# A change to a kernel

A Trainium2 kernel in Tile for eight cores. Each change is traced through the code before it is run; then its result is given, and at the end why.

## The inputs

From the reference program:

~~~python
D_MODEL = 1024
BATCH = 1
SEQ = 2048
DEPTH = 1
N_MIXERS = 2
N_LRU = (DEPTH + N_MIXERS - 1) // N_MIXERS
N_SSD = DEPTH // N_MIXERS
CONV_W = 4
EPS = 1e-6
LRU_WIDTH = D_MODEL
LRU_HEADS = 8
LRU_BLOCK = LRU_WIDTH // LRU_HEADS
LRU_C = 8.0
SSD_D_INNER = 2 * D_MODEL
SSD_HEAD_DIM = 64
SSD_HEADS = SSD_D_INNER // SSD_HEAD_DIM
SSD_GROUPS = 4
SSD_HPG = SSD_HEADS // SSD_GROUPS
SSD_STATE = 128
SSD_CHUNK = 128
SSD_CONV_DIM = SSD_D_INNER + 2 * SSD_GROUPS * SSD_STATE
SSD_IN_DIM = SSD_D_INNER + SSD_CONV_DIM + SSD_HEADS
N_EXPERTS = 16
N_EXPERT_GROUPS = 4
EXPERTS_PER_GROUP = N_EXPERTS // N_EXPERT_GROUPS
TOP_K = 2
D_EXPERT = D_MODEL // 4
kernel_name = "hybrid_rglru_ssd_grouped_moe_adaln"
~~~

The reference program's inputs, by name, type and shape, before any split over the cores:

~~~text
x: bfloat16 [1, 2048, 1024]
c: bfloat16 [1, 1024]
ada_w: bfloat16 [1, 1024, 6144]
ada_b: bfloat16 [1, 6144]
norm1_g: bfloat16 [1, 1024]
norm2_g: bfloat16 [1, 1024]
lru_w_in: bfloat16 [1, 1024, 2048]
lru_conv_w: bfloat16 [1, 4, 1024]
lru_conv_b: bfloat16 [1, 1024]
lru_wa: bfloat16 [1, 8, 128, 128]
lru_ba: bfloat16 [1, 1024]
lru_wx: bfloat16 [1, 8, 128, 128]
lru_bx: bfloat16 [1, 1024]
lru_lambda: bfloat16 [1, 1024]
lru_w_out: bfloat16 [1, 1024, 1024]
ssd_w_in: bfloat16 [0, 1024, 5152]
ssd_conv_w: bfloat16 [0, 4, 3072]
ssd_conv_b: bfloat16 [0, 3072]
ssd_dt_bias: bfloat16 [0, 32]
ssd_a_log: bfloat16 [0, 32]
ssd_d: bfloat16 [0, 32]
ssd_norm_g: bfloat16 [0, 2048]
ssd_w_out: bfloat16 [0, 2048, 1024]
router_w: bfloat16 [1024, 16]
router_b: bfloat16 [16]
moe_w_gate: bfloat16 [1, 16, 1024, 256]
moe_w_up: bfloat16 [1, 16, 1024, 256]
moe_w_down: bfloat16 [1, 16, 256, 1024]
final_norm_g: bfloat16 [1024]
~~~

## The kernel

This version passes the check below. Parts that the changes do not touch are left out, as marked.

~~~python
import math
import concourse.bass as bass
from concourse.libnrt import PhysicalAddress, get_dma_mask_from_physical, logical_to_physical_core_id
from concourse import mybir
BF = mybir.dt.bfloat16
F32 = mybir.dt.float32
I32 = mybir.dt.int32
AF = mybir.ActivationFunctionType
OP = mybir.AluOpType
AX = mybir.AxisListType
EIGHT = ("core_a", "core_b", "hbm")
GROUPS = [list(range(8))]
EPS = 1e-6
TILES = (6, 14)
BATCHES = (2, 2, 1, 1, 1, 1, 1, 1)
def input_shard_spec():
    return {
        "lru_conv_w": (None, None, EIGHT),
        "lru_conv_b": (None, EIGHT),
        "lru_wa": (None, EIGHT, None, None),
        "lru_ba": (None, EIGHT),
        "lru_wx": (None, EIGHT, None, None),
        "lru_bx": (None, EIGHT),
        "lru_lambda": (None, EIGHT),
    }
def kernel(tc, ins, outs):
# ... lines 27 to 31 left out
    V, S, G, T = nc.vector, nc.scalar, nc.gpsimd, nc.tensor
    ET = mybir.EngineType
    with (
# ... lines 35 to 38 left out
        tc.tile_pool(name="dr", bufs=1, space=bass.MemoryType.DRAM) as dp,
# ... lines 40 to 43 left out
    ):
        def bank(name):
            return pp.tile([128, 512], F32, name=name, tag="bank")
        def abank(name):
            return ap_.tile([128, 512], F32, name=name, tag="acc")
        def tbank(name):
            return tp.tile([128, 8, 128], BF, name=name, tag="tbank")
        def gate(dst, src):
            V.tensor_copy(dst, src)
# ... lines 53 to 59 left out
        ct = cp.tile([128, 8], BF, name="ct")
        def load_x(h):
            t = bp.tile([128, 1024], BF, name=f"x{h}")
            for s in range(2):
                nc.sync.dma_start(out=t[s * 64 : s * 64 + 64, :], in_=xv[h, s, bass.ds(pid, 1)].rearrange("o i n -> (o i) n"))
            xt.append(t)
        S.preload_act_table_set("natural_log_exp_and_others")
        rowsA = cp.tile([16, 128], BF, name="rowsA")
        rowsB = cp.tile([8, 128], BF, name="rowsB")
        warm = cp.tile([128, 1], F32, name="warm")
        V.memset(warm[:], 0.0)
        ones = cp.tile([128, 128], BF, name="ones")
        V.memset(ones[:], 1.0)
        mhalf = cp.tile([128, 1], F32, name="mhalf")
        V.memset(mhalf[:], -0.5)
        epst = cp.tile([128, 1], F32, name="epst")
        V.memset(epst[:], EPS)
        lnh = cp.tile([128, 1], F32, name="lnh")
        V.memset(lnh[:], math.log(0.5))
        identf = cp.tile([128, 128], F32, name="identf")
        G.memset(identf[:], 1.0)
        G.affine_select(out=identf[:], in_=identf[:], compare_op=OP.is_equal, fill=0.0, base=0, pattern=[[-1, 128]], channel_multiplier=1)
        ident = cp.tile([128, 128], BF, name="ident")
# ... lines 83 to 85 left out
        adabA = cp.tile([1, 256], BF, name="adabA")
# ... lines 87 to 90 left out
        adaA = mp.tile([128, 8, 256], BF, name="adaA", tag="ada")
        nc.sync.dma_start(out=adaA[:], in_=adaw[:, :, bass.ds(pid * 256, 256)])
        load_x(1)
        win = mp.tile([128, 8, 2, 128], BF, name="win", tag="win")
# ... lines 95 to 100 left out
        wax = mp.tile([128, 2, 128], BF, name="wax")
        goff = pid * 256 + 2048 + eid // 2 * 2048
        adab = cp.tile([1, 256], BF, name="adab")
        adabB = cp.tile([1, 256], BF, name="adabB")
        rb = cp.tile([1, 16], BF, name="rb")
        rw = cp.tile([128, 8, 16], BF, name="rw")
        def late_loads():
            nc.sync.dma_start(out=wax[:, 0, :], in_=ins["lru_wa"][0, 0])
            nc.sync.dma_start(out=wax[:, 1, :], in_=ins["lru_wx"][0, 0])
            nc.sync.dma_start(out=adab[:], in_=ins["ada_b"][:, bass.ds(goff, 256)])
            nc.sync.dma_start(out=adabB[:], in_=ins["ada_b"][:, bass.ds(pid * 256 + 3072, 256)])
            nc.sync.dma_start(out=rb[:], in_=ins["router_b"].rearrange("(o e) -> o e", o=1))
            nc.sync.dma_start(out=rw[:], in_=ins["router_w"].rearrange("(k p) e -> p k e", p=128))
        def rstd_from(ss, name):
            ms = sp.tile([128, 1], F32, name=f"ms_{name}", tag="ms")
            V.tensor_scalar(ms[:], ss, 1.0 / 1024, EPS, OP.mult, OP.add)
            r = sp.tile([128, 1], F32, name=f"r_{name}", tag="rstd")
            G.tensor_tensor(r[:], ms[:], mhalf[:], OP.pow)
            return r
        hA = [bp.tile([128, 2, 4096], BF, name=f"hA{h}", tag=f"H{h}") for h in range(2)]
        modA = cp.tile([128, 8, 2], F32, name="modA")
        modB = cp.tile([128, 8, 2], F32, name="modB")
        g12 = cp.tile([128, 2, 1024], BF, name="g12")
        Vall = cp.tile([128, 8, 16], BF, name="Vall")
        yr = [bp.tile([128, 8, 128], BF, name=f"yr{h}") for h in range(2)]
        x1d = dp.tile([2048, 1024], BF, name="x1d")
        meta = cp.tile([128, 16, 10], BF, name="meta")
        def send_in(cc, sems, o, i, **kw):
            r = sems.pop(0)
            inc = cc.remote_dma_broadcast_einops(o, i, remote_sem=r, **kw)
            cc.wait_inc(r, inc, acquire=[o])
        def coll(stream, o, i, **kw):
            send_in(rcc, rsems, o, i, **kw)
        cneg = cp.tile([128, 8], F32, name="cneg")
        cond = cp.tile([128, 8], BF, name="cond")
# ... lines 136 to 139 left out
        def mod_cols(w, brow, name):
            mps = bank(f"modp{name}")
            for n in range(2):
                for k in range(8):
                    T.matmul(mps[:, n : n + 1], lhsT=w[:, k, n * 128 : n * 128 + 128], rhs=cond[:, k : k + 1], start=(k == 0), stop=False)
                T.matmul(mps[:, n : n + 1], lhsT=brow[0:1, n * 128 : n * 128 + 128], rhs=ones[0:1, 0:1], start=False, stop=True)
            own = cp.tile([128, 2], F32, name=f"mod_own{name}")
            V.tensor_copy(own[:], mps[:, 0:2])
            return own
        def normed(h):
            junk = sp.tile([128, 1024], BF, name="junk", tag="junk", bufs=1)
            ss = sp.tile([128, 1], F32, name="ss", tag="ss")
            S.activation(junk[:], xt[h][:], AF.Square, accum_out=ss[:])
            r = rstd_from(ss[:], f"n1{h}")
            xn = sp.tile([128, 1024], BF, name="xn", tag="xn")
            V.tensor_scalar(xn[:], xt[h][:], r[:], None, OP.mult)
            return xn
        hn = []
        with tc.collective(replica_groups=GROUPS, shared_outs=[hA[0][:], hA[1][:], modA[:]], sems=5, stream="a") as cc:
            sems = list(cc.sems)
            def gather_x(h, xn, between=None):
                pt = tbank(f"pt{h}")
                for k in range(8):
                    T.transpose(pt[:, k, :], xn[:, k * 128 : (k + 1) * 128], ident[:])
                own = mp.tile([128, 2, 8, 64], BF, name=f"own{h}")
                for q in range(2):
                    V.tensor_copy(own[:, q], pt[:, :, q * 64 : q * 64 + 64])
                    send_in(cc, sems, hA[h][:, q].rearrange("p (r f) -> p r f", r=8), own[:, q].rearrange("p k t -> p (k t)"), repeat="R p f -> S p R f")
                    if between is not None and q == 0:
                        between()
                    hn.append(hA[h][:, q].rearrange("p (r k t) -> p r k t", r=8, k=8))
            xTt = []
            def flip_x(h):
                pt = pp.tile([128, 8, 128], BF, name=f"xT{h}", tag="bank")
                for k in range(8):
                    T.transpose(pt[:, k, :], xt[h][:, k * 128 : (k + 1) * 128], ident[:])
                t = mp.tile([128, 8, 128], BF, name=f"xTt{h}")
                S.copy(t[:], pt[:])
                xTt.append(t)
            xn0 = normed(0)
            flip_x(0)
            def send_mod():
                mA = mod_cols(adaA, adabA, "A")
                send_in(cc, sems, modA[:], mA[:], repeat="R p f -> S p R f")
# ... lines 184 to 194 left out
        iota = cp.tile([128, 128], I32, name="iota")
        G.iota(iota[:], pattern=[[1, 128]], base=0, channel_multiplier=0)
        pidx = cp.tile([128, 1], I32, name="pidx")
        G.iota(pidx[:], pattern=[[1, 1]], base=0, channel_multiplier=1)
        qi = cp.tile([128, 16], I32, name="qi")
        G.iota(qi[:], pattern=[[1024, 2], [64, 8]], base=0, channel_multiplier=0)
        thi = cp.tile([128, 8, 4, 17], I32, name="thi")
        G.iota(thi[:], pattern=[[0, 8], [0, 4], [128, 17]], base=0, channel_multiplier=0)
        trif = cp.tile([128, 128], F32, name="trif")
        G.memset(trif[:], 1.0)
        G.affine_select(out=trif[:], in_=trif[:], compare_op=OP.is_ge, fill=0.0, base=0, pattern=[[1, 128]], channel_multiplier=-1)
        ltg = cp.tile([128, 4, 4], F32, name="ltg")
        G.memset(ltg[:], 1.0)
        G.affine_select(out=ltg[:], in_=ltg[:], compare_op=OP.is_gt, fill=0.0, base=0, pattern=[[1, 4], [-1, 4]], channel_multiplier=0)
        condr = mp.tile([128, 8, 128], BF, name="condr")
        G.tensor_copy(condr[:], cond[:, :, None].to_broadcast([128, 8, 128]))
        thr = cp.tile([128, 8, 4, 17], F32, name="thr")
# ... lines 212 to 220 left out
        cols = cp.tile([128, 24], F32, name="cols")
# ... lines 222 to 224 left out
        a1 = cp.tile([128, 8], F32, name="a1")
        V.scalar_tensor_tensor(a1[:], shsc[:, 8:16], 1.0, cols[:, 0:8], OP.add, OP.mult)
        b1 = cp.tile([128, 8], BF, name="b1")
        V.tensor_copy(b1[:], shsc[:, 0:8])
        wins = mp.tile([128, 8, 2, 128], BF, name="wins")
        binc = cp.tile([128, 2], F32, name="binc")
        def scaled_in(t):
            for k in range(8):
                V.tensor_scalar(wins[:, k, t], win[:, k, t], a1[:, k : k + 1], None, OP.mult)
            bps = bank("bps")
            for k in range(8):
                T.matmul(bps[:, 0:1], lhsT=win[:, k, t, :], rhs=b1[:, k : k + 1], start=(k == 0), stop=(k == 7))
            V.tensor_copy(binc[:, t : t + 1], bps[:, 0:1])
        scaled_in(1)
        hba = cp.tile([128, 2], F32, name="hba")
        V.tensor_scalar(hba[:], cols[:, 21:23], 0.5, None, OP.mult)
        lam = cols[:, 23:24]
        ab = cp.tile([128, 1], F32, name="ab")
        S.activation(ab[:], lam, AF.Abs)
        ex = cp.tile([128, 1], F32, name="ex")
        S.activation(ex[:], ab[:], AF.Exp, scale=-1.0)
        lnv = cp.tile([128, 1], F32, name="lnv")
        S.activation(lnv[:], ex[:], AF.Ln, bias=1.0)
        mx = cp.tile([128, 1], F32, name="mx")
        V.tensor_scalar(mx[:], lam, -1.0, 0.0, OP.mult, OP.max)
        c1 = cp.tile([128, 1], F32, name="c1")
        V.tensor_scalar(c1[:], lnv[:], mx[:], -4.0, OP.add, OP.mult)
        c1b = cp.tile([128, 1], F32, name="c1b")
        V.tensor_scalar(c1b[:], c1[:], -2.0**-22, None, OP.add)
        diag = mp.tile([128, 4, 128], BF, name="diag")
        for k in range(4):
            V.tensor_scalar(diag[:, k, :], ident[:], cols[:, 16 + k : 17 + k], None, OP.mult)
        xbr = mp.tile([128, 3 + 2048], BF, name="xbr")
        V.memset(xbr[:, 0:3], 0.0)
        yT = [mp.tile([128, 8, 2, 64], BF, name=f"yT{h}") for h in range(2)]
# ... lines 260 to 262 left out
        def inproj(s, t):
            if t:
                p = tp.tile([128, 512], F32, name="px", tag="tbank")
            else:
                p = pgs[s] = bank("pg")
            for k in range(8):
                T.matmul(p[:], lhsT=wins[:, k, t, :], rhs=hn[s][:, :, k, :], start=(k == 0), stop=(k == 7))
            if t:
                pxs[s] = p
        def pre(s):
            c0 = 3 + s * 512
            V.tensor_scalar(xbr[:, c0 : c0 + 512], pxs[s][:], binc[:, 1:2], None, OP.add)
        def gelu(s):
            gel[s] = mp.tile([128, 512], BF, name="gel", bufs=4)
            S.activation(gel[s][:], pgs[s][:], AF.Gelu_apprx_tanh, bias=binc[:, 0:1])
        def conv(s):
            c0 = s * 512
            pc = bank("pc")
            for k in range(4):
                T.matmul(pc[:], lhsT=diag[:, k, :], rhs=xbr[:, c0 + k : c0 + k + 512], start=(k == 0), stop=(k == 3))
            pcs[s] = pc
        def biased(s):
            pc = pcs[s]
            xbs[s] = mp.tile([128, 512], BF, name="xb", bufs=2)
            V.tensor_scalar(xbs[s][:], pc[:], cols[:, 20:21], None, OP.add)
        def gates(s):
            pr, pi = abank("pr"), abank("pi")
            T.matmul(pr[:], lhsT=wax[:, 0, :], rhs=xbs[s][:], start=True, stop=True)
            T.matmul(pi[:], lhsT=wax[:, 1, :], rhs=xbs[s][:], start=True, stop=True)
            prs[s] = (pr, pi)
        def tanhs(s):
            pr, pi = prs[s]
            trs[s] = mp.tile([128, 512], F32, name="tr", bufs=2)
            ti = mp.tile([128, 512], BF, name="ti", bufs=2)
            S.activation(trs[s][:], pr[:], AF.Tanh, scale=0.5, bias=hba[:, 0:1])
            S.activation(ti[:], pi[:], AF.Tanh, scale=0.5, bias=hba[:, 1:2])
            tis[s] = ti
        def gated(s):
            ti = tis[s]
            ixs[s] = mp.tile([128, 512], BF, name="ix", bufs=2)
            V.scalar_tensor_tensor(ixs[s][:], ti[:], 1.0, xbs[s][:], OP.add, OP.mult)
        def decay(s):
            avs[s] = mp.tile([128, 512], F32, name="av", bufs=2)
            S.activation(avs[s][:], trs[s][:], AF.Exp, scale=c1[:], bias=c1b[:])
        def squared(s):
            ws[s] = mp.tile([128, 512], F32, name="w", bufs=2)
            V.scalar_tensor_tensor(ws[s][:], avs[s][:], 1.0 - 2.0**-23, avs[s][:], OP.min, OP.mult)
        def sqrt(s):
            S.activation(ws[s][:], ws[s][:], AF.Ln, scale=-1.0, bias=1.0)
            sqs[s] = mp.tile([128, 512], BF, name="sq", bufs=2)
            S.activation(sqs[s][:], ws[s][:], AF.Exp, scale=0.5, bias=lnh[:])
        hss = {}
        def bv(s):
            b = mp.tile([128, 512], BF, name="bv", bufs=2)
            V.tensor_tensor(b[:], ixs[s][:], sqs[s][:], OP.mult)
            return b
        def scan(s, b):
            hss[s] = mp.tile([128, 512], BF, name="hs", bufs=2)
            V.tensor_tensor_scan(hss[s][:], avs[s][:], b[:], 0.0 if s == 0 else hss[s - 1][:, 511:512], OP.mult, OP.add)
        def out_gate(s):
            V.tensor_tensor(yT[s // 2][:, :, s % 2, :], hss[s][:].rearrange("p (r t) -> p r t", r=8), gel[s][:].rearrange("p (r t) -> p r t", r=8), OP.mult)
        def recur(s):
            scan(s, bv(s))
            out_gate(s)
        def exchange(h):
            coll("y", yr[h][:], yT[h][:].rearrange("p r s t -> p r (s t)"), rearrange="R p S f -> S p R f")
        def table(name):
            S.preload_act_table_set(name)
        LNEXP, GELU, SILU = "natural_log_exp_and_others", "gelu_apprx_tanh_and_others", "silu_and_others"
# ... lines 332 to 334 left out
        adaG = mp.tile([128, 8, 256], BF, name="adaG", tag="ada")
        adaB = mp.tile([128, 8, 256], BF, name="adaB", tag="win")
        wown = mp.tile([128, 1024], BF, name="wown")
        wov = ins["lru_w_out"][0].rearrange("(k p) n -> p k n", p=128)
        wout = wp.tile([128, 8, 1024], BF, name="wout", tag="W")
        wgu = wp.tile([128, 4, 8, 512], BF, name="wgu")
        wd = wp.tile([128, 4, 2, 1024], BF, name="wd")
        fgs = {n: cp.tile([64 * n, 512], BF, name=f"fg{n}") for n in (1, 2)}
        def load_out(q, src):
            gate(wout[0:1, q * 4, 0:1], src)
            nc.sync.dma_start(out=wout[:, q * 4 : q * 4 + 4], in_=wov[:, q * 4 : q * 4 + 4])
        def load_down(g, src):
            gate(wd[0:1, g, 0, 0:1], src)
            nc.sync.dma_start(out=wd[:, g], in_=ins["moe_w_down"][0, bass.ds(eid + 4 * g, 1)].rearrange("o (k p) d -> p (o k) d", p=128))
        def load_up(g, n, src):
            gate(wgu[0:1, g, 0, n * 256 : n * 256 + 1], src)
            nc.sync.dma_start(out=wgu[:, g, :, n * 256 : n * 256 + 256], in_=ins[("moe_w_gate", "moe_w_up")[n]][0, bass.ds(eid + 4 * g, 1)].rearrange("o (k p) f -> p (o k) f", p=128))
        def fold_g2(g, k, e=V):
            e.tensor_tensor(wd[:, g, k], wd[:, g, k], g12[:, 1, :], OP.mult)
# ... lines 354 to 379 left out
        iotaf = cp.tile([128, 128], F32, name="iotaf")
        V.tensor_copy(iotaf[:], iota[:])
        iotab = cp.tile([128, 128], BF, name="iotab")
        V.tensor_copy(iotab[:], iota[:])
        tri = cp.tile([128, 128], BF, name="tri")
        V.tensor_copy(tri[:], trif[:])
        lt = cp.tile([128, 4, 4, 4], F32, name="lt")
        V.tensor_copy(lt[:], ltg[:, None, :, :].to_broadcast([128, 4, 4, 4]))
        tki_ = cp.tile([128, 2], I32, name="tki_")
        V.tensor_single_scalar(tki_[:, 0:1], pidx[:], 63, OP.bitwise_and)
        V.tensor_single_scalar(tki_[:, 1:2], pidx[:], 6, OP.logical_shift_right)
        tkf = cp.tile([128, 2], F32, name="tkf")
        V.tensor_copy(tkf[:], tki_[:])
        V.tensor_scalar(tkf[:, 1:2], tkf[:, 1:2], 512.0, None, OP.mult)
        tokB = cp.tile([128, 16], F32, name="tokB")
        V.tensor_copy(tokB[:], qi[:])
        V.tensor_scalar(tokB[:], tokB[:], tkf[:, 1:2], None, OP.add)
        p31i = cp.tile([128, 1], I32, name="p31i")
        V.tensor_single_scalar(p31i[:], pidx[:], 31, OP.bitwise_and)
        p31 = cp.tile([128, 1], F32, name="p31")
        V.tensor_copy(p31[:], p31i[:])
        selz = cp.tile([128, 224], BF, name="selz")
        V.memset(selz[:], 0.0)
        V.tensor_scalar(selz[:, 96:128], iotaf[:, 0:32], p31[:], None, OP.is_equal)
        rst0 = cp.tile([128, 4, 16], F32, name="rst0")
        V.memset(rst0[:], 1.0)
        V.memset(rst0[:, :, 0:1], 0.0)
        rst1 = cp.tile([128, 4, 8], F32, name="rst1")
        V.tensor_copy(rst1[:], rst0[:, :, 0:8])
        trim = cp.tile([128, 128], BF, name="trim")
# ... lines 410 to 421 left out
        g12o = cp.tile([128, 256], BF, name="g12o")
# ... lines 423 to 439 left out
        wt = pp.tile([128, 8, 128], BF, name="wt", tag="bank")
# ... lines 441 to 452 left out
        woT = mp.tile([128, 8, 128], BF, name="woT")
# ... lines 454 to 458 left out
        a2 = cp.tile([128, 8], F32, name="a2")
        V.scalar_tensor_tensor(a2[:], shsc2[:, 8:16], 1.0, cols[:, 8:16], OP.add, OP.mult)
        b2 = cp.tile([128, 8], F32, name="b2")
        V.tensor_copy(b2[:], shsc2[:, 0:8])
        def halves(f, hl):
            V.tensor_copy(hl[:, :, 0, :], f[:])
            V.tensor_tensor(hl[:, :, 1, :], f[:], hl[:, :, 0, :], OP.subtract)
        rwf = cp.tile([128, 8, 16], F32, name="rwf")
        V.tensor_tensor(rwf[:], rw[:], a2[:, :, None].to_broadcast([128, 8, 16]), OP.mult)
        rwbf = mp.tile([128, 8, 16], F32, name="rwbf")
# ... lines 469 to 472 left out
        rwg = cp.tile([128, 8, 16], BF, name="rwg")
        V.tensor_tensor(rwg[:], rwf[:], g1p[:, 0:8, None].to_broadcast([128, 8, 16]), OP.mult)
        gated(3)
        rwh = cp.tile([128, 8, 2, 16], BF, name="rwh")
        halves(rwf, rwh)
        rwb = mp.tile([128, 8, 2, 16], BF, name="rwb")
# ... lines 479 to 485 left out
        vown = cp.tile([128, 16], BF, name="vown")
# ... lines 487 to 500 left out
        lb = cp.tile([128, 16], F32, name="lb")
        V.tensor_reduce(lb[:], lbp[:, 0:272].rearrange("p (k e) -> p e k", e=16), AX.X, OP.add)
        for h in range(2):
            t = cp.tile([128, 16], F32, name=f"xl{h}")
# ... lines 505 to 511 left out
        def residual(h, n):
            if n == 0:
                x1bs[h] = bp.tile([128, 1024], BF, name=f"x1b{h}")
                ss2s[h] = sp.tile([128, 2], F32, name="ss2")
# ... lines 516 to 524 left out
        def add_residual(h, n):
            x1b, po = x1bs[h], pos_[h, n]
            c = slice(n * 512, n * 512 + 512)
            t1 = sp.tile([128, 512], F32, name="t1")
            V.tensor_tensor(t1[:], po[:], g12[:, 0, c], OP.mult)
            V.tensor_tensor(x1b[:, c], t1[:], xt[h][:, c], OP.add)
        def squares(h, n):
            c = slice(n * 512, n * 512 + 512)
            junk = sp.tile([128, 1024], BF, name="junk", tag="junk", bufs=1)
            S.activation(junk[:, c], x1bs[h][:, c], AF.Square, accum_out=ss2s[h][:, n : n + 1])
        def send_rows(h, q):
            coll("r", x1d[h * 1024 + q * 512 : h * 1024 + q * 512 + 512].rearrange("(r i) n -> r i n", r=8), x1bs[h][q * 64 : q * 64 + 64], repeat="R i n -> S R i n")
        mts = {}
        def route(h, fill=()):
            fill = list(fill)
            lp, ss2 = lps[h], ss2s[h]
            ss = sp.tile([128, 1], F32, name="ss", tag="ss")
            V.tensor_reduce(ss[:], ss2[:], AX.X, OP.add)
            r = sp.tile([128, 1], F32, name=f"r_n2{h}", tag="rstd")
            S.activation(r[:], ss[:], AF.Ln, scale=1.0 / 1024, bias=epst[:])
            S.activation(r[:], r[:], AF.Exp, scale=-0.5)
            lg = sp.tile([128, 16], F32, name="lg")
# ... lines 547 to 552 left out
            nm = sp.tile([128, 1], F32, name="nm")
            V.tensor_reduce(nm[:], lg[:], AX.X, OP.max, negate=True)
            e = sp.tile([128, 4, 4], F32, name="e")
            S.activation(e[:].rearrange("p g e -> p (g e)"), lg[:], AF.Exp, bias=nm[:])
            if fill:
                fold_g2(*fill.pop(0))
            yield 3
            shp = [128, 4, 4, 4]
            gt = sp.tile(shp, F32, name="gt4")
            ge = sp.tile(shp, F32, name="ge4")
# ... lines 563 to 565 left out
            mt = mts[h] = sp.tile([128, 10], BF, name="mt")
# ... lines 567 to 573 left out
            rk = sp.tile([128, 4, 4], F32, name="rk4")
            V.tensor_reduce(rk[:], gt[:], AX.X, OP.add)
            yield
            top = sp.tile([128, 4, 4], F32, name="top")
            V.scalar_tensor_tensor(top[:], rk[:], 1.5, e[:], OP.is_lt, OP.mult)
            yield
            gs = sp.tile([128, 4], F32, name="gs")
            V.tensor_reduce(gs[:], top[:], AX.X, OP.add)
            yield
            gm = sp.tile([128, 1], F32, name="gm")
            V.tensor_reduce(gm[:], gs[:], AX.X, OP.max)
            yield
            eq = sp.tile([128, 4], F32, name="eq")
# ... lines 587 to 589 left out
            cum = sp.tile([128, 4], F32, name="cum")
            V.tensor_tensor_scan(cum[:], ones[:, 0:4], eq[:], 0.0, OP.mult, OP.add)
            yield
            ohf = sp.tile([128, 4], F32, name="ohf")
# ... lines 594 to 598 left out
            g4 = sp.tile([128, 4], F32, name="g4")
# ... lines 600 to 604 left out
        def run(*gens):
            todo = [[g, 0] for g in gens]
            while todo:
                for it in list(todo):
                    if it[1]:
                        it[1] -= 1
                        continue
                    r = next(it[0], "end")
                    if r == "end":
                        todo.remove(it)
                    elif isinstance(r, int):
                        it[1] = r
        def chain(*gens):
            for g in gens:
                yield from g
        def folds(*gk):
            for g, k in gk:
                yield 4
                fold_g2(g, k)
# ... lines 624 to 641 left out
        def second_half():
            scan(3, bv3)
            yield
            out_gate(3)
            exchange(1)
            send_rows(0, 0)
            yield
# ... lines 649 to 653 left out
        for _ in range(9):
            wp_ = bank("wp_")
            T.matmul(wp_[:], lhsT=ident[:], rhs=hss[2][:], start=True, stop=True)
        for n in range(2):
            residual(1, n)
# ... lines 659 to 665 left out
        def rest_of_second():
            yield 3
            add_residual(1, 1)
            squares(1, 1)
            yield 5
            yield from route(1)
        mx_pool.__exit__(None, None, None)
        with tc.sbuf_pool(name="moe", bufs=1) as kp:
            rA = bp.tile([128, 8, 1024], BF, name="rA", tag="H0")
            rB = kp.tile([128, 2, 1024], BF, name="rB")
            recv = [rA[:, j] for j in range(8)] + [rB[:, j] for j in range(2)]
            ogA = bp.tile([128, 8, 1024], BF, name="ogA", tag="H1")
            ogB = wp.tile([128, 8, 1024], BF, name="ogB", tag="W")
            ogC = kp.tile([128, 4, 1024], BF, name="ogC")
            ogs = [ogA[:, 0:4], ogA[:, 4:8], ogB[:, 0:2], ogB[:, 2:4], ogB[:, 4:6], ogB[:, 6:8], ogC[:, 0:2], ogC[:, 2:4]]
            left = cp.tile([128, 16, 4], BF, name="left")
            tsd = dp.tile([sum(TILES), 128], I32, name="tsd")
            tis2 = {}
            flag = kp.tile([1, 1], I32, name="flag")
            def sort(ps):
                NT, Q = TILES[ps], (8, 16)[ps]
                NJ = NT // 2
# ... lines 688 to 690 left out
                W = 4 * Q
                tot = cps[:, 0:W].rearrange("p (g q) -> p g q", g=4)
                cmt = cps[:, W : 2 * W].rearrange("p (g q) -> p g q", g=4)
                yield "cps"
                T.matmul(tot, lhsT=ones[:], rhs=oh, start=True, stop=True)
                T.matmul(cmt, lhsT=trim[:], rhs=oh, start=True, stop=True)
                inc = kp.tile([128, 4, Q], F32, name=f"inc{ps}")
                V.tensor_tensor_scan(inc[:].rearrange("p g q -> p (g q)"), (rst1, rst0)[ps][:].rearrange("p g q -> p (g q)"), cps[:, 0:W], 0.0, OP.mult, OP.add)
                yield
                R, I0, I1 = ((8, 1, 9), (4, 0, 16))[ps]
                cmp = kp.tile([128, R, 4, I1 - I0], F32, name=f"cmp{ps}")
                V.tensor_tensor(cmp[:], inc[:, None, :, Q - 1 : Q].to_broadcast([128, R, 4, I1 - I0]), thr[:, 0:R, :, I0:I1], (OP.is_ge, OP.is_gt)[ps])
                yield
                base = kp.tile([128, R], F32, name=f"base{ps}")
                V.tensor_reduce(base[:], cmp[:].rearrange("p r g i -> p r (g i)"), AX.X, OP.add)
                yield
                rank_ = kp.tile([128, 4, Q], F32, name=f"rank{ps}")
                V.tensor_tensor(rank_[:], cmt, inc[:], OP.add)
                yield
                pm = kp.tile([128, 4, Q], F32, name=f"pm{ps}")
                V.scalar_tensor_tensor(pm[:], base[:, 0:4, None].to_broadcast([128, 4, Q]), 128.0, rank_[:], OP.mult, OP.add)
                yield
                if ps == 0:
                    lim = kp.tile([128, 4], F32, name="lim")
                    lim2 = kp.tile([128, 4], F32, name="lim2")
# ... lines 716 to 718 left out
                    ok = kp.tile([128, 4, Q], F32, name="ok")
# ... lines 720 to 728 left out
                pos = kp.tile([128, Q], F32, name=f"pos{ps}")
                V.tensor_reduce(pos[:], pm[:].rearrange("p g q -> p q g"), AX.X, OP.add)
                yield
                posi = kp.tile([128, Q], I32, name=f"posi{ps}")
                V.tensor_scalar(posi[:], pos[:], -1.0, None, OP.add)
                yield
                hl = kp.tile([128, 2, Q], I32, name=f"hl{ps}")
# ... lines 736 to 739 left out
                hlb = kp.tile([128, 2, Q], BF, name=f"hlb{ps}")
                V.tensor_copy(hlb[:], hl[:])
                yield
                ahot = kp.tile([128, Q, NT], BF, name=f"ahot{ps}")
                V.tensor_tensor(ahot[:], iotab[:, None, 0:NT].to_broadcast([128, Q, NT]), hlb[:, 0, :, None].to_broadcast([128, Q, NT]), OP.is_equal)
                yield
                val = kp.tile([128, Q, 6], BF, name=f"val{ps}")
# ... lines 747 to 751 left out
                rr = kp.tile([128, Q, NT, 6], BF, name=f"rr{ps}")
                G.tensor_tensor(rr[:], ahot[:, :, :, None].to_broadcast([128, Q, NT, 6]), val[:, :, None, :].to_broadcast([128, Q, NT, 6]), OP.mult)
                bhot = kp.tile([128, Q, 128], BF, name=f"bhot{ps}")
# ... lines 755 to 761 left out
                sv = kp.tile([128, NT, 6], F32, name=f"sv{ps}")
                V.tensor_copy(sv[:].rearrange("p t v -> p (t v)"), srt[:, 0 : NT * 6])
                yield
                me = kp.tile([128, NJ, 6], F32, name=f"me{ps}")
                V.tensor_copy(me[:], sv[:].rearrange("p (j h) v -> p h j v", h=2)[:, bass.ds(half, 1), :, :].rearrange("p o j v -> p (o j) v"))
                yield
                tki = kp.tile([128, NJ], I32, name=f"tki{ps}")
# ... lines 769 to 771 left out
                rs = kp.tile([128, NJ], F32, name=f"rs{ps}")
# ... lines 773 to 775 left out
                cmg = kp.tile([1, NJ, 3], F32, name=f"cmg{ps}")
                V.tensor_tensor(cmg[:], mine.to_broadcast([1, NJ, 3]), base[0:1, None, 1:4].to_broadcast([1, NJ, 3]), OP.is_ge)
                yield
                nsf = kp.tile([1, NJ], F32, name=f"nsf{ps}")
                V.tensor_reduce(nsf[:], cmg[:], AX.X, OP.add)
                yield
                ns = kp.tile([1, NJ], I32, name=f"ns{ps}")
# ... lines 783 to 789 left out
            def leftover(d):
                oh, ok = d["rest"]
                V.tensor_tensor(left[:, 0:8].rearrange("p q g -> p g q"), oh, ok[:], OP.subtract)
            def final_index(ps):
                d, NT = ds[ps], TILES[ps]
                tg = kp.tile([128, NT], F32, name=f"tg{ps}")
                V.tensor_reduce(tg[:], d["sv"][:, :, 1:3], AX.X, OP.add)
                ts = kp.tile([128, NT], I32, name=f"ts{ps}")
# ... lines 798 to 801 left out
                if ps == 1:
                    nb = (NT - n) // 2
                    tsb = kp.tile([128, 2, nb], I32, name="tsb")
# ... lines 805 to 809 left out
                    ti = kp.tile([128, 2, nb], I32, name="tis")
# ... lines 811 to 813 left out
            def batch_index(b):
                ti = kp.tile([128, 4], I32, name=f"ti{b}")
                tis2[b] = [ti[:, u : u + 1] for u in range(4)]
                c = 2 * sum(BATCHES[:b])
                for s in range(2):
                    for t in range(4):
                        p = s * 64 + t * 16
                        nc.sync.dma_start(out=ti[p : p + 16, :], in_=tsd[c + t, :].rearrange("(x s a) -> s a x", s=2, a=16)[s])
            todo = [(ps, j) for ps in range(2) for j in range(TILES[ps] // 2)]
            N = len(todo)
            ds, xg, xns, hTs, pts, ats, acts, regs, pgus = {}, {}, {}, {}, {}, {}, {}, {}, {}
            def fetch(i):
                ps, j = todo[i]
                d = ds[ps]
                xg[i] = kp.tile([128, 1024], BF, name="xg", bufs=5)
                G.indirect_dma_start(out=xg[i][:], out_offset=None, in_=d["x1"], in_offset=bass.IndirectOffsetOnAxis(ap=d["tki"][:, j : j + 1], axis=0))
            def norm(i, on_act=False):
                ps, j = todo[i]
                xns[i] = kp.tile([128, 1024], BF, name="xn2", bufs=2)
                if on_act:
                    S.activation(xns[i][:], xg[i][:], AF.Copy, scale=ds[ps]["rs"][:, j : j + 1])
                    return
                V.tensor_scalar(xns[i][:], xg[i][:], ds[ps]["rs"][:, j : j + 1], None, OP.mult)
            def flip(i, spare=False):
                pts[i] = [pp.tile([128, 8, 128], BF, name=n, tag="bank") if spare else tbank(n) for n in ("ptv", "pts")]
                for k in range(8):
                    T.transpose(pts[i][k % 2][:, k // 2, :], xns[i][:, k * 128 : (k + 1) * 128], ident[:])
            def modulate(i, between=None):
                hTs[i] = [kp.tile([128, 4, 128], BF, name=f"hT{u}", bufs=2) for u in range(2)]
                for k in range(8):
                    if k % 2 == 0:
                        V.tensor_scalar(hTs[i][0][:, k // 2, :], pts[i][0][:, k // 2, :], a2[:, k : k + 1], b2[:, k : k + 1], OP.mult, OP.add)
                        if between is not None:
                            between()
                    else:
                        S.activation(hTs[i][1][:, k // 2, :], pts[i][1][:, k // 2, :], AF.Identity, bias=b2[:, k : k + 1], scale=a2[:, k : k + 1])
            def group_of(i):
                ps, j = todo[i]
                regs[i] = T.value_load(ds[ps]["ns"][0:1, j : j + 1], min_val=0, max_val=3)
            def expert(i):
                pgus[i] = bank("pgu")
                for k in range(8):
                    T.matmul(pgus[i][:], lhsT=hTs[i][k % 2][:, k // 2, :], rhs=wgu[:, bass.ds(regs[i], 1), k, :].rearrange("p o f -> p (o f)"), start=(k == 0), stop=(k == 7))
            def swish(i):
                sl = kp.tile([128, 256], BF, name="sl", bufs=2)
                S.activation(sl[:], pgus[i][:, 0:256], AF.Silu)
                return sl
            def glu(i, sl):
                ps, j = todo[i]
                acts[i] = kp.tile([128, 256], BF, name="act", bufs=2)
                V.scalar_tensor_tensor(acts[i][:], sl[:], ds[ps]["me"][:, j, 0:1], pgus[i][:, 256:512], OP.mult, OP.mult)
            def flip_act(i):
                ats[i] = pp.tile([128, 8, 128], BF, name="at", tag="bank")
                for k in range(2):
                    T.transpose(ats[i][:, k, :], acts[i][:, k * 128 : (k + 1) * 128], ident[:])
            def take_act(i):
                at = ats[i]
                ats[i] = kp.tile([128, 2, 128], BF, name="aT", bufs=2)
                V.tensor_copy(ats[i][:], at[:, 0:2, :])
            e4 = kp.tile([128, 4], F32, name="e4")
            G.memset(e4[:], 0.0)
            G.memset(e4[:, 0:1], 1.0)
            adds = kp.tile([128, 1], F32, name="adds")
            G.tensor_copy(adds[:], e4[:, bass.ds(eid, 1)])
            identx = kp.tile([128, 128], BF, name="identx")
            G.tensor_tensor(identx[:], ident[:], adds[:].to_broadcast([128, 128]), OP.mult)
            def down(i, tail=False):
                po = [bank("pd0"), bank("pd1")]
                if tail:
                    T.matmul(po[1][:], lhsT=identx[:], rhs=xg[i][:, 512:1024], start=True, stop=False)
                for m in range(2):
                    for k in range(2):
                        T.matmul(po[m][:], lhsT=ats[i][:, k, :], rhs=wd[:, bass.ds(regs[i], 1), k, m * 512 : m * 512 + 512].rearrange("p o f -> p (o f)"), start=(k == 0 and not (tail and m)), stop=(k == 1))
                return po
            def give(i, po, tail=False):
                part = kp.tile([128, 1024], BF, name="part", bufs=2)
                for m in range(2):
                    c = slice(m * 512, m * 512 + 512)
                    if tail and m:
                        S.copy(part[:, c], po[m][:])
                    else:
                        V.scalar_tensor_tensor(part[:, c], xg[i][:, c], adds[:], po[m][:], OP.mult, OP.add)
                send_in(cc, sems, recv[i], part[:], rearrange="R (S a) f -> S (R a) f")
            pairs = {}
            for n in (1, 2):
                p = pairs[n] = kp.tile([64 * n, 64 * n], F32, name=f"pair{n}")
                for m in range(2):
                    G.tensor_tensor(p[:, 32 * n * m : 32 * n * m + 32 * n], identf[0 : 64 * n, 0 : 32 * n], identf[0 : 64 * n, 32 * n : 64 * n], OP.add)
            def tf32(name):
                return tp.tile([128, 512], F32, name=name, tag="tbank")
            def collect(b, place=abank):
                nr, first = BATCHES[b], sum(BATCHES[:b])
                n = 64 * nr
                acc = place("acc")
                for j in range(nr):
                    for m in range(2):
                        q = m * nr + j
                        T.matmul(acc[0:n], lhsT=selz[:, 96 - 32 * q : 96 - 32 * q + n], rhs=recv[first + j][:, m * 512 : m * 512 + 512], start=(j, m) == (0, 0), stop=(j, m) == (nr - 1, 1))
                return b, n, acc
            def square(b, n, acc):
                ss = kp.tile([128, 1], F32, name="ssf", bufs=4)
                junk = sp.tile([128, 1024], BF, name="junk", tag="junk", bufs=1)
                S.activation(junk[0:n, 0:512], acc[0:n], AF.Square, accum_out=ss[0:n])
                return ss
            def pair_up(n, ss, place=abank):
                pr = place("pair")
                T.matmul(pr[0:n, 0:1], lhsT=pairs[n // 64][:], rhs=ss[0:n], start=True, stop=True)
                return pr
            def final_rstd(n, pr, tail=False):
                r = sp.tile([128, 1], F32, name="rf", tag="rstd")
                if tail:
                    S.activation(r[0:n], pr[0:n, 0:1], AF.Ln, scale=1.0 / 1024, bias=epst[0:n])
                    S.activation(r[0:n], r[0:n], AF.Exp, scale=-0.5)
                    return r
                ms = sp.tile([128, 1], F32, name="msf", tag="ms")
                V.tensor_scalar(ms[0:n], pr[0:n, 0:1], 1.0 / 1024, EPS, OP.mult, OP.add)
                G.tensor_tensor(r[0:n], ms[0:n], mhalf[0:n], OP.pow)
                return r
            def part_of(mask, m):
                bits = [1 << k for k in range(16) if mask >> k & 1]
                n = len(bits) // 2
                return sum(bits[m * n : m * n + n] if m == 0 else bits[n:])
            def to_first(sem, og, o, nt):
                for arm in tc.SwitchCoreId([ET.Pool], n=128):
                    me = arm.logical % 8
                    first = arm.logical - me
                    masks = [get_dma_mask_from_physical(logical_to_physical_core_id(first + r), logical_to_physical_core_id(first)) for r in range(8)]
                    to = PhysicalAddress.from_phys(logical_to_physical_core_id(first), node_id=0)
                    h = 16 * nt
                    u, p = me * h // 128, me * h % 128
                    cc.remote_dma_fused(
                        [
                            bass.RemoteDMATransfer(
                                dma_engine_mask=part_of(masks[me], m),
                                src=o[m * h : m * h + h, :],
                                dst=bass.Dst(og[p : p + h, u, m * 512 : m * 512 + 512], rid=to.rid, pnc=to.pnc, write_sem=sem.sem),
                            )
                            for m in range(2)
                        ]
                    )
                    if me == 0:
                        cc.wait_inc(sem, sum(m.bit_count() for m in masks), acquire=[og])
            def emit(b, n, acc, r):
                o = kp.tile([128, 512], BF, name="o", bufs=2)
                V.scalar_tensor_tensor(o[0:n], acc[0:n], r[0:n], fgs[n // 64][:], OP.mult, OP.mult)
                to_first(sems.pop(0), ogs[b], o, n // 32)
            def weigh(b, n, acc):
                t = kp.tile([128, 512], F32, name="tfg", bufs=2)
                V.tensor_tensor(t[0:n], acc[0:n], fgs[n // 64][:], OP.mult)
                return t
            def emit_last(b, n, t, r):
                o = kp.tile([128, 512], BF, name="o", bufs=2)
                V.tensor_scalar(o[0:n], t[0:n], r[0:n], None, OP.mult)
                to_first(sems.pop(0), ogs[b], o, n // 32)
            def scatter(b, ts):
                for arm in tc.SwitchCoreId([ET.Pool], n=128):
                    if arm.logical % 8:
                        continue
                    for t in ts:
                        i = G.indirect_dma_start(out=out[0], out_offset=bass.IndirectOffsetOnAxis(ap=tis2[b][t], axis=0), in_=ogs[b][:, t, :], in_offset=None, oob_is_err=False)
                        tc.declare_no_dep(i.ins, group="out", reason="disjoint rows")
                        tc.add_to_no_dep_group("out", i.ins)
            def until(g, label):
                while next(g, label) != label:
                    pass
            def first_tokens():
                yield from sort(0)
                for i in range(3):
                    fetch(i)
# ... lines 983 to 988 left out
            def warm_pe(n, w=wgu):
                for g in range(n):
                    wp_ = bank("wp_")
                    T.matmul(wp_[:], lhsT=ident[:], rhs=wgu[:, g % 4, 0, :] if g < 4 else wd[:, g % 4, 1, 0:512], start=True, stop=True)
            warm_pe(9)
            for i in range(3):
# ... lines 995 to 999 left out
            warm_pe(1)
            flip(1, spare=True)
            V.tensor_copy(left[:, 8:16], meta[:, 8:16, 0:4])
            with tc.collective(replica_groups=GROUPS, shared_outs=[rA[:], rB[:], ogA[:], ogB[:], ogC[:]], sems=N + 8, stream="ret") as cc:
                sems = list(cc.sems)
                second = sort(1)
                until(second, "cps")
                def step():
                    next(second)
                def steps(n):
                    for _ in range(n):
                        next(second)
# ... lines 1012 to 1015 left out
                steps(3)
                sl = swish(0)
                expert(1)
                steps(2)
                glu(0, sl)
                step()
                sl = swish(1)
                step()
                flip_act(0)
                norm(2)
                take_act(0)
                flip(2)
                until(second, "srt")
# ... lines 1029 to 1031 left out
                for i in range(3, 6):
                    fetch(i)
                glu(1, sl)
                give(0, down(0))
                expert(2)
                flip_act(1)
                take_act(1)
                sl = swish(2)
                glu(2, sl)
                until(second, "end")
                part1 = down(1)
                flip_act(2)
                norm(3)
                group_of(3)
                flip(3)
                modulate(3)
                give(1, part1)
                take_act(2)
                norm(4)
                final_index(0)
                final_index(1)
                for b in range(2):
                    batch_index(b)
                behind = {5: (0, range(2)), 6: (0, range(2, 4)), 7: (1, range(2))}
                gather = {5: 1, 6: 2, 7: 3, 8: 4}
                def rounds(lo, hi, n, done=None, ss=None):
                    for i in range(lo, hi):
                        expert(i)
                        if i + 1 < n:
                            group_of(i + 1)
                        sl = swish(i)
                        if (i, n) == (N - 2, N):
                            norm(N - 1, True)
                        if i == n - 1:
                            table(LNEXP)
                        if done is not None:
                            done = (*done, final_rstd(done[1], pair_up(done[1], ss, tf32 if lo == N - 2 else abank)))
                        if i == n - 1:
                            break
                        flip(i + 1)
                        glu(i, sl)
                        modulate(i + 1)
                        if i == 4:
                            first = collect(0)
                            ss = square(*first)
                        po = down(i - 1)
                        flip_act(i)
                        if i == 4:
                            pr = pair_up(first[1], ss)
                        if i + 2 < n:
                            norm(i + 2, True)
                        fin = collect(gather[i]) if i in gather else None
                        give(i - 1, po)
                        take_act(i)
                        if i + 3 < n:
                            fetch(i + 3)
                        if i == 8:
                            scatter(1, range(2, 4))
                        if i in behind:
                            scatter(*behind[i])
                        if done is not None:
                            emit(*done)
                            done = None
                        if i == 4:
                            emit(*first, final_rstd(first[1], pr))
                        if fin is not None:
                            ss = square(*fin)
                            done = fin
                    return i, sl, done, ss
                def last_round(i, sl, done):
                    b = i - 4
                    t2 = 2 if b == 4 else 0
                    glu(i, sl)
                    scatter(b - 3, [t2])
                    po = down(i - 1, True)
                    flip_act(i)
                    give(i - 1, po, True)
                    take_act(i)
                    scatter(b - 3, [t2 + 1])
                    emit(*done)
                    po = down(i, True)
                    scatter(b - 2, [0])
                    give(i, po, True)
                    scatter(b - 2, [1])
                    f7 = collect(b, tf32)
                    s7 = square(*f7)
                    p7 = pair_up(f7[1], s7, tf32)
                    t7 = weigh(*f7)
                    r7 = final_rstd(f7[1], p7, True)
                    emit_last(*f7[0:2], t7, r7)
                    scatter(b - 1, range(2))
                    warm_pe(3)
                    f8 = collect(b + 1, abank)
                    s8 = square(*f8)
                    t8 = weigh(*f8)
                    r8 = final_rstd(f8[1], pair_up(f8[1], s8, tf32), True)
                    scatter(b, range(2))
                    emit_last(*f8[0:2], t8, r8)
                    f9 = collect(b + 2, bank)
                    s9 = square(*f9)
                    t9 = weigh(*f9)
                    r9 = final_rstd(f9[1], pair_up(f9[1], s9, bank), True)
                    emit_last(*f9[0:2], t9, r9)
                    scatter(b + 1, range(2))
                    scatter(b + 2, range(2))
                i, sl, done, ss = rounds(3, N - 2, N - 1)
                more = nc.values_load(flag[0:1, 0:1], min_val=0, max_val=1)
                left_sems = list(sems)
                with tc.If(more == 1, preferred_fallthrough_block=False) as cmp:
                    fetch(N - 1)
                    cc.rebase()
                    last_round(*rounds(N - 2, N, N, done, ss)[0:3])
                with cmp.Else():
                    sems[:] = left_sems
                    cc.rebase()
                    last_round(*rounds(N - 2, N - 1, N - 1, done, ss)[0:3])
~~~

## The check

Each version is built for the chip and then run in the instruction-level simulator with its race detector on. The run must end, and the outputs must be finite and agree with the reference within bounds. A version can fail by a data race, a semaphore race, a deadlock, NaN or inf, wrong values, a read of memory that it has not written, or a refusal by the build. The simulator fills memory that was never written with NaN and refuses most reads of bytes that still belong to an earlier tile. Tile gives a tile its slot at its first write; tiles of one tag take their slots in the order in which the code first writes them, while other ready work may be reordered; a deadlock over slots is found when the kernel is built.

## Change 1, to the kernel above

~~~diff
--- before.py
+++ after.py
@@ -877,13 +877,15 @@
             G.tensor_copy(adds[:], e4[:, bass.ds(eid, 1)])
             identx = kp.tile([128, 128], BF, name="identx")
             G.tensor_tensor(identx[:], ident[:], adds[:].to_broadcast([128, 128]), OP.mult)
-            def down(i, tail=False):
+            def down(i, tail=False, between=None):
                 po = [bank("pd0"), bank("pd1")]
                 if tail:
                     T.matmul(po[1][:], lhsT=identx[:], rhs=xg[i][:, 512:1024], start=True, stop=False)
                 for m in range(2):
                     for k in range(2):
                         T.matmul(po[m][:], lhsT=ats[i][:, k, :], rhs=wd[:, bass.ds(regs[i], 1), k, m * 512 : m * 512 + 512].rearrange("p o f -> p (o f)"), start=(k == 0 and not (tail and m)), stop=(k == 1))
+                    if between is not None and m == 0:
+                        between()
                 return po
             def give(i, po, tail=False):
                 part = kp.tile([128, 1024], BF, name="part", bufs=2)
@@ -953,16 +955,19 @@
                     )
                     if me == 0:
                         cc.wait_inc(sem, sum(m.bit_count() for m in masks), acquire=[og])
-            def emit(b, n, acc, r):
-                o = kp.tile([128, 512], BF, name="o", bufs=2)
+            def finish(b, n, acc, r):
+                o = kp.tile([128, 512], BF, name="o", bufs=4)
                 V.scalar_tensor_tensor(o[0:n], acc[0:n], r[0:n], fgs[n // 64][:], OP.mult, OP.mult)
-                to_first(sems.pop(0), ogs[b], o, n // 32)
+                return b, o, n // 32
+            def emit(*done):
+                b, o, nt = finish(*done)
+                to_first(sems.pop(0), ogs[b], o, nt)
             def weigh(b, n, acc):
                 t = kp.tile([128, 512], F32, name="tfg", bufs=2)
                 V.tensor_tensor(t[0:n], acc[0:n], fgs[n // 64][:], OP.mult)
                 return t
             def emit_last(b, n, t, r):
-                o = kp.tile([128, 512], BF, name="o", bufs=2)
+                o = kp.tile([128, 512], BF, name="o", bufs=4)
                 V.tensor_scalar(o[0:n], t[0:n], r[0:n], None, OP.mult)
                 to_first(sems.pop(0), ogs[b], o, n // 32)
             def scatter(b, ts):
@@ -1054,6 +1059,11 @@
                     batch_index(b)
                 behind = {5: (0, range(2)), 6: (0, range(2, 4)), 7: (1, range(2))}
                 gather = {5: 1, 6: 2, 7: 3, 8: 4}
+                def rest_of_round(b, o, nt, fin):
+                    scatter(*behind[N - 3])
+                    cc.rebase()
+                    to_first(sems.pop(0), ogs[b], o, nt)
+                    return fin, square(*fin)
                 def rounds(lo, hi, n, done=None, ss=None):
                     for i in range(lo, hi):
                         expert(i)
@@ -1087,6 +1097,8 @@
                             fetch(i + 3)
                         if i == 8:
                             scatter(1, range(2, 4))
+                        if i == N - 3:
+                            return i, sl, (*finish(*done), fin), None
                         if i in behind:
                             scatter(*behind[i])
                         if done is not None:
@@ -1103,15 +1115,14 @@
                     t2 = 2 if b == 4 else 0
                     glu(i, sl)
                     scatter(b - 3, [t2])
-                    po = down(i - 1, True)
-                    flip_act(i)
+                    po = down(i - 1, True, lambda: flip_act(i))
+                    take_act(i)
                     give(i - 1, po, True)
-                    take_act(i)
                     scatter(b - 3, [t2 + 1])
+                    po = down(i, True)
+                    give(i, po, True)
+                    scatter(b - 2, [0])
                     emit(*done)
-                    po = down(i, True)
-                    scatter(b - 2, [0])
-                    give(i, po, True)
                     scatter(b - 2, [1])
                     f7 = collect(b, tf32)
                     s7 = square(*f7)
@@ -1139,9 +1150,7 @@
                 left_sems = list(sems)
                 with tc.If(more == 1, preferred_fallthrough_block=False) as cmp:
                     fetch(N - 1)
-                    cc.rebase()
-                    last_round(*rounds(N - 2, N, N, done, ss)[0:3])
+                    last_round(*rounds(N - 2, N, N, *rest_of_round(*done))[0:3])
                 with cmp.Else():
                     sems[:] = left_sems
-                    cc.rebase()
-                    last_round(*rounds(N - 2, N - 1, N - 1, done, ss)[0:3])
+                    last_round(*rounds(N - 2, N - 1, N - 1, *rest_of_round(*done))[0:3])
~~~

### Trace

1. The diff, hunk by hunk.
 - `down` gains `between`, called after the `m == 0` matmuls. It touches tag "bank" (pd0, pd1, and `at` through the callback).
 - `emit` is split into `finish` (the VectorE write of `o`) and `to_first`. Tag "o" goes from 2 to 4 slots in `finish` and `emit_last`.
 - `rest_of_round` is new: it runs `scatter(*behind[N - 3])`, `cc.rebase()`, one `sems.pop(0)`, `to_first` and `square`.
 - `rounds` returns early at `i == N - 3`, with a repacked `done` and `None` for `ss`.
 - `last_round`: `flip_act(i)` moves inside `down(i - 1)`, `take_act(i)` moves ahead of `give(i - 1)`, and `down(i)`/`give(i)` move ahead of `scatter(b - 2, [0])` and `emit(*done)`.
 - Both arms call `rest_of_round(*done)`, and `cc.rebase()` moves into it.

2. Index arithmetic of the early return. TILES (6, 14) gives 3 + 7 tiles, so N = 10 and N - 3 = 7. The first call is `rounds(3, 8, 9)`, i = 3..7. At i = 3, `gather` has no entry and `done` is None. At i = 4, batch 0 goes through `first`. At i = 5, `fin = collect(1)` and `done = fin`. At i = 6, `done` gains its rstd, batch 1 is emitted, and `fin = collect(2)` becomes `done`. At i = 7, `done` becomes `(2, 64, acc, r)` and `fin = collect(3)`; `give(6)` and `take_act(7)` run before the new return. `fetch` is skipped, since 10 < 9 is false. The second call starts at 8, so the return cannot fire there.

3. Do the packed tuples match? `finish(*done)` receives four values and returns `b, o, n // 32` = (2, o, 2). With `fin` appended, `done` is (2, o, 2, (3, 64, acc)), and `rest_of_round(b, o, nt, fin)` takes exactly four. It returns `fin, square(*fin)`, which fill `done` and `ss` in `rounds(N - 2, N, N, *...)`. There `done[1]` = 64 and `pair_up` gets the new `ss`. The `None` in the outer `ss` is never read. `emit(*first, final_rstd(...))` at i = 4 also passes four values. Names and shapes agree.

4. Is any removed work lost? The old i = 7 tail did `scatter(1, range(2))`, emit of batch 2, and `square` of batch 3. The scatter, batch 2's `to_first` and the `square` now run in each arm; batch 2's `finish` runs once, before the If. In the If arm, `rounds(8, 10, 10)` at i = 8 does `scatter(1, range(2, 4))`, then `emit` of batch 3, and `square` of batch 4. In the Else arm, `rounds(8, 9, 9)` breaks at i = 8 and `last_round` has b = 4, t2 = 2: `scatter(1, [2])`, then `scatter(1, [3])`. Every row set of batch 1 is still scattered once per arm.

5. Semaphore pops. `left_sems = list(sems)` is taken before the If, now with one more semaphore left. The If arm pops for batch 2, give(7), batch 3, give(8), give(9), batch 4, batches 5, 6, 7. The Else arm restores with `sems[:] = left_sems` before `rest_of_round(*done)` is evaluated on the next line, so it pops the same one first. The total over the If path is 10 gives and 8 emits, equal to `sems=N + 8`. No object is waited on more than once per path. Swapping give(i) and emit changes which object each takes, but it is the same swap in one program for all cores. How `flag` is computed is left out; gives inside the arms already need it equal across cores. No second increment source appears for any one semaphore.

6. Is `cc.rebase()` too late in the arm? In the If arm `fetch(N - 1)` and `scatter` precede it, and no `cc` call does. `scatter` uses only `tc.SwitchCoreId` and a Pool indirect DMA. The first `cc` operations of the arm, `remote_dma_fused` and `wait_inc` in `to_first`, come after it. The body of `rebase` is unseen, so nothing further is claimed.

7. Can the moved scatter read `ogs[1]` before it lands? Its arrival is waited for by `cc.wait_inc(sem, ..., acquire=[og])` in batch 1's `to_first` at i = 6, before the If. The scatter reads `ogA[:, 4:8]`, later on Pool. In the If arm `scatter(b - 2)` is batch 3, emitted at i = 8; in the Else arm it is batch 2, sent by `rest_of_round`. Neither depends on the delayed `emit(*done)`, which is batch 4 or batch 3. `scatter(b - 1)` follows that emit. The reads stay behind their waits.

8. The `o` tile crossing the If. It is written by VectorE in `finish` before the branch and read by remote DMA in both arms, so its slot may stay held until the Else ends. Slots: o0, o1 and o2 are written before the If. The If arm writes o3..o7, five tiles, with at least three slots free to circulate even if o2 is never released there. The Else arm writes o3..o6. With allocation from a free pool none of them needs o2's slot, and each earlier `o` is freed by the end of its own send. No cycle forms. The enlarged count covers this case.

9. Space: two extra slots of 512 bf16, 2048 bytes per partition. The pool totals are partly left out. As a rough comparison, the printed tiles of the pool that closes before "moe" sum to about 66,000 bytes (ten of 4096, nine of 2048, and `xbr`, `diag` and some 512-byte ones), while "moe" with the larger `o` comes to about 63,000. That leaves no visible overflow, though the full total cannot be formed.

10. `flip_act(i)` within an open accumulation. For `down(i - 1, True, ...)` TensorE order is: identx into pd1 with start, two matmuls into pd0 (start, then stop), two transposes into `at`, then two matmuls into pd1 without start. Do the transposes clear pd1's bits? The Trainium skill's PSUM page confines the clearing to the written 2 KiB bank and quadrants. `at` is its own live tile of one full bank, [128, 8, 128] bf16 = 2048 bytes. pd1's sum survives. The operands exist: `glu(i, sl)` writes `acts[i]` first, and the lambda binds the `i` of `last_round` while `down` reads `ats[i - 1]`, already an SBUF tile.

11. Slots of "bank" under the new order. Before, pd0, pd1 and `at` also coexisted ahead of `give`. Now `at`'s first write precedes pd1's last, and `take_act` precedes `give` on VectorE. Could `at` wait on a release behind `take_act`? With three slots it cannot: pgu(i) is released by `glu(i)`, leaving pd1, pd0 and `at`. The pool's size is left out; printed uses need about two "tbank" (`ptv`, `pts`) and two "acc" (`pr`, `pi`) of eight banks, which fits four for "bank". No certain cycle.

12. `take_act(i)` ahead of `give`. `aT` has two slots: aT(i - 1) is being read by `down(i - 1)`, and aT(i) takes the slot of aT(i - 2), whose readers are earlier on TensorE. `part` has two slots, for give(i - 1) and give(i), in unchanged order.

13. The delayed emit and `acc`. `finish` in `emit(*done)` reads its `acc` after `give(i)`. `f7` goes to "tbank", so no "acc" slot is wanted before that read; `f8` uses `abank` afterwards. `collect(b)` needs recv 7 (If) from give(7) in round 8, or recv 6 (Else) from give(6) before the branch. `square` inside each arm gets its own `ssf` and `junk`, and `fin`'s accumulator already crossed the branch for its emit.

14. Weighing: every moved read has its writer and wait before it, semaphores pair in both arms, and PSUM banks stay distinct. The riskiest new access is the remote DMA reading `o` inside both arms after a write outside, closed by `bufs=4` and Tile's tracking from `finish`. What remains open is the unseen pool size and `rebase`. The forecast is a pass.

Verdict before the run: it passes the check (chance of passing: 82 in 100).

### Result

The version passed the check.

## Why change 1 passed

A near version deadlocked:

~~~text
concourse.bass_interp.DeadlockException: Deadlock detected!
Tile acc_2613 (needed by I-2614, InstMatmult from kernel.py::913) is waiting for a slot of tag 'acc' (without tag= or offset=, a tile's tag is its name) of pool 'pa' (bufs=2); all of that tag's slots are held by acc_1963, acc_2277.
If the tiles on a line above must be live at the same time, raise bufs= for their tag or give some of them another tag.
Core 0, ins I-2615, InstMatmult from kernel.py::913 deadlocked waiting for instruction I-2614, InstMatmult from kernel.py::913 to start in instruction I-2615
[cut]
~~~

From that version to this one:

~~~diff
--- before.py
+++ after.py
@@ -956,8 +956,11 @@
                     if me == 0:
                         cc.wait_inc(sem, sum(m.bit_count() for m in masks), acquire=[og])
-            def emit(b, n, acc, r):
-                o = kp.tile([128, 512], BF, name="o", bufs=2)
+            def finish(b, n, acc, r):
+                o = kp.tile([128, 512], BF, name="o", bufs=4)
                 V.scalar_tensor_tensor(o[0:n], acc[0:n], r[0:n], fgs[n // 64][:], OP.mult, OP.mult)
-                to_first(sems.pop(0), ogs[b], o, n // 32)
+                return b, o, n // 32
+            def emit(*done):
+                b, o, nt = finish(*done)
+                to_first(sems.pop(0), ogs[b], o, nt)
             def weigh(b, n, acc):
                 t = kp.tile([128, 512], F32, name="tfg", bufs=2)
@@ -965,5 +968,5 @@
                 return t
             def emit_last(b, n, t, r):
-                o = kp.tile([128, 512], BF, name="o", bufs=2)
+                o = kp.tile([128, 512], BF, name="o", bufs=4)
                 V.tensor_scalar(o[0:n], t[0:n], r[0:n], None, OP.mult)
                 to_first(sems.pop(0), ogs[b], o, n // 32)
@@ -1057,8 +1060,8 @@
                 behind = {5: (0, range(2)), 6: (0, range(2, 4)), 7: (1, range(2))}
                 gather = {5: 1, 6: 2, 7: 3, 8: 4}
-                def rest_of_round(done, fin):
+                def rest_of_round(b, o, nt, fin):
                     scatter(*behind[N - 3])
                     cc.rebase()
-                    emit(*done)
+                    to_first(sems.pop(0), ogs[b], o, nt)
                     return fin, square(*fin)
                 def rounds(lo, hi, n, done=None, ss=None):
@@ -1096,5 +1099,5 @@
                             scatter(1, range(2, 4))
                         if i == N - 3:
-                            return i, sl, (done, fin), None
+                            return i, sl, (*finish(*done), fin), None
                         if i in behind:
                             scatter(*behind[i])
~~~

The weakest place is the "acc" tag across the If. After i = 7 two accumulators exist: batch 2's, awaiting its final multiply, and batch 3's `fin`. `return i, sl, (*finish(*done), fin), None` runs that multiply before the branch, so batch 2's bank has no reader in either arm. Only batch 3's accumulator crosses, as in the passing kernel, and one slot stays free for `collect(4)` at i = 8 in the If arm. What crosses instead is `o`, in SBUF, with `bufs=4`.

The near version returned `(done, fin)` and called `emit(*done)` inside `rest_of_round`, in both arms. The message says tag 'acc' of pool 'pa' has `bufs=2`, and acc_1963 and acc_2277 hold both slots while acc_2613 waits; counted from the hunk headers, line 913 is the matmul in `collect`, and in code order the holders are batch 2's and batch 3's accumulators and the waiting tile is batch 4's, from `collect(4)` in the If arm. Both held tiles still had readers in the Else arm, so the If arm's reads could not free them. The deciding rule is that a slot is released only after all of its tile's accessors; that is Tile's rule, and the message shows its effect. That deadlock was found while building.

On a chip. No chip run of this version is shown, and a pass in the simulator leaves that open.

The trace in hindsight. The forecast was right, but the deciding point was only half reached. Step 12 is false for the If arm: aT(7) is written before the branch and also read by `down(7)` in the Else arm, so its slot stays held and aT(9) takes the slot of aT(8) instead, once `down(8)` has read it. Nothing in `down(8)` waits for `take_act(9)`, so no cycle forms and the conclusion stands. Step 7 is loose about the wait: `cc.wait_inc` at i = 6 only declares the count and holds nothing there; the scatter, as a later read of the acquired buffer, is what waits, inside the arm. Steps 2 to 4 follow the tuples correctly, and step 5's count of 10 gives and 8 emits recounts to N + 8 = 18. Step 8 applies the right reasoning, a tile held until the Else ends, but only to `o`. Step 13 notes that `fin`'s accumulator crosses the branch; it omits that `finish` before the branch frees batch 2's and that `collect(4)` needs a slot in the If arm. Step 14 therefore names `o` as the main risk. Steps 6, 9 and 11 rest on left-out lines: `rebase`, pool totals and the "bank" count. The pass settles those doubts for this build and simulator.

To carry over. When work is moved into both arms of a Tile If, list every tile written before the branch and read in either arm, count its slot as held throughout both, and check that each tag still has a slot for each arm's new tiles. Finishing a PSUM tile's last read before the branch keeps its bank free.
